# A change to a kernel

A Trainium2 kernel in raw Bass. Each change is traced through the code before it is run; then its result is given, and at the end why.

## The inputs

From the reference program:

~~~python
D_MODEL = 1024
BATCH = 1
SEQ = 2048
DEPTH = 1
DEC_BATCH = 8
DEC_SEQ = 4
PAST_LEN = 4096
PAGE_SIZE = 128
R_HEADS = 8
R_HEAD_DIM = 64
R_WIDTH = R_HEADS * R_HEAD_DIM
DECAY_RANK = 64
ICLR_RANK = 64
SHIFT_WIDTH = 3 * R_WIDTH + DECAY_RANK + ICLR_RANK
GN_EPS = 64e-5
A_HEADS = 8
A_KV_HEADS = 2
A_HEAD_DIM = 64
A_WIDTH = A_HEADS * A_HEAD_DIM
A_GROUP = A_HEADS // A_KV_HEADS
KV_WIDTH = A_KV_HEADS * A_HEAD_DIM
IDX_HEADS = 8
IDX_DIM = 32
TOPK_MAX = 256
Q_BLOCK = 128
PLE_DIM = 256
RMS_EPS = 1e-6
SPLITS = (SHIFT_WIDTH, R_WIDTH, A_WIDTH, KV_WIDTH, KV_WIDTH, IDX_HEADS * IDX_DIM, IDX_DIM, IDX_HEADS, A_WIDTH, D_MODEL, D_MODEL)
N_IN_COLS = SHIFT_WIDTH + R_WIDTH + 2 * A_WIDTH + 2 * KV_WIDTH + IDX_HEADS * IDX_DIM + IDX_DIM + IDX_HEADS + 2 * D_MODEL
kernel_name = "rwkv7_dsa_gated_hybrid_step"
_drawn_inputs = setup_inputs
def setup_inputs(seed: int = 0) -> dict:
    key = jax.random.key(seed)
    ks = jax.random.split(key, 32)
    f32 = jnp.float32
    nrm = lambda i, shape, scale: jax.random.normal(ks[i], shape, f32) * scale
    n_pages = PAST_LEN // PAGE_SIZE
    n_used = DEC_BATCH * n_pages
    n_phys = (n_used * 5) // 4
    perm = jax.random.permutation(ks[0], n_phys)
    page_table = perm[:n_used].reshape(DEC_BATCH, n_pages).astype(jnp.int32)
    return {
        'x_prompt': nrm(1, (BATCH, SEQ, D_MODEL), 1.0),
        'x_sample': nrm(2, (DEC_BATCH, DEC_SEQ, D_MODEL), 1.0),
        'p_prompt': nrm(3, (DEPTH, BATCH, SEQ, PLE_DIM), 1.0),
        'p_sample': nrm(4, (DEPTH, DEC_BATCH, DEC_SEQ, PLE_DIM), 1.0),
        'state_rwkv': nrm(5, (DEPTH, DEC_BATCH, R_HEADS, R_HEAD_DIM, R_HEAD_DIM), 0.5),
        'state_shift': nrm(6, (DEPTH, DEC_BATCH, SHIFT_WIDTH), 1.0),
        'cache_kv': nrm(7, (DEPTH, n_phys, PAGE_SIZE, 2, A_KV_HEADS, A_HEAD_DIM), 1.0),
        'cache_idx_k': nrm(8, (DEPTH, n_phys, PAGE_SIZE, IDX_DIM), 1.0),
        'page_table': page_table,
        'g_pre': 1.0 + nrm(9, (DEPTH, D_MODEL), 0.1),
        'w_in': nrm(10, (DEPTH, D_MODEL, N_IN_COLS), D_MODEL ** -0.5),
        'mu_shift': jax.random.uniform(ks[11], (DEPTH, SHIFT_WIDTH), f32),
        'w0': nrm(12, (DEPTH, R_WIDTH), 0.5),
        'w2': nrm(13, (DEPTH, DECAY_RANK, R_WIDTH), DECAY_RANK ** -0.5),
        'a0': nrm(14, (DEPTH, R_WIDTH), 0.1),
        'a2': nrm(15, (DEPTH, ICLR_RANK, R_WIDTH), ICLR_RANK ** -0.5),
        'k_k': 1.0 + nrm(16, (DEPTH, R_WIDTH), 0.1),
        'k_a': 1.0 + nrm(17, (DEPTH, R_WIDTH), 0.1),
        'r_k': nrm(18, (DEPTH, R_HEADS, R_HEAD_DIM), 0.1),
        'lnx_g': 1.0 + nrm(19, (DEPTH, R_WIDTH), 0.1),
        'lnx_b': nrm(20, (DEPTH, R_WIDTH), 0.01),
        'w_out_rwkv': nrm(21, (DEPTH, R_WIDTH, D_MODEL), R_WIDTH ** -0.5),
        'w_out_dsa': nrm(22, (DEPTH, A_WIDTH, D_MODEL), A_WIDTH ** -0.5),
        'w_out': nrm(23, (DEPTH, D_MODEL, D_MODEL), D_MODEL ** -0.5),
        'g_post': 1.0 + nrm(24, (DEPTH, D_MODEL), 0.1),
        'w_ple': nrm(25, (DEPTH, PLE_DIM, D_MODEL), PLE_DIM ** -0.5),
        'w_ple_gate': nrm(26, (DEPTH, D_MODEL, D_MODEL), D_MODEL ** -0.5),
    }
def setup_inputs(seed=0):
    import zlib
    import numpy as np
    out = dict(_drawn_inputs(seed))
    spreads = {}
    factors = {'k_k': 2.72, 'lnx_b': 8.0}
    for name, (base, spread) in spreads.items():
        noise = np.random.default_rng([zlib.crc32(name.encode()), seed]).standard_normal(out[name].shape)
        drawn = base * np.exp(spread * noise) if base else spread * noise
        out[name] = __import__('jax').numpy.asarray(drawn.astype(out[name].dtype))
    for name, factor in factors.items():
        out[name] = (out[name] * factor).astype(out[name].dtype)
    return out
~~~

## The kernel

This version passes the check below. Parts that the changes do not touch are left out, as marked.

~~~python
import concourse.bass as bass
import concourse.mybir as mybir
import numpy as np
from contextlib import ExitStack
F32 = mybir.dt.float32
BF16 = mybir.dt.bfloat16
I32 = mybir.dt.int32
U8 = mybir.dt.uint8
ALU = mybir.AluOpType
ACT = mybir.ActivationFunctionType
AX = mybir.AxisListType
D, T, PL = 1024, 2048, 256
SB, ST, PAST, PAGE = 8, 4, 4096, 128
NS = SB * ST
RH, HD, RW, SHIFT = 8, 64, 512, 1664
AH, KVH, G = 8, 2, 4
# ... lines 17 to 19 left out
P = 128
KD = D // P
NT = T // P
TG = T // 512
HT_W = T + NS
CG, CW = 5, HT_W // 5
# ... lines 26 to 48 left out
        self.eng, self.sem, self.n = eng, sem, 0
# ... lines 50 to 63 left out
class Stage:
# ... lines 65 to 69 left out
    def __exit__(self, *a):
        done = self.ctx.__exit__(*a)
# ... lines 72 to 74 left out
    def sb(self, name, shape, dt=F32):
        return self.ctx.enter_context(self.nc.sbuf_tensor(f"{self.name}_{name}", shape, dt))
    def ps(self, name, shape=(P, 512), dt=F32):
        return self.ctx.enter_context(self.nc.psum_tensor(f"{self.name}_{name}", list(shape), dt))
    def sem(self, name):
        self.used.append(self.nc.alloc_semaphore(f"{self.name}_{name}"))
# ... lines 81 to 90 left out
NA, NBB = len(A_BLOCKS), len(B_BLOCKS)
# ... lines 92 to 103 left out
    for _, _, width in index_units():
        for _ in range(2):
# ... lines 106 to 110 left out
def stage_front(nc, t, k, h_t, z_t, z_s, w_idx, w_idx_s, scores, part):
    NPG = PAST // PAGE
    NPH = t["cache_idx_k"].shape[1]
    with Stage(nc, "fro") as s:
# ... lines 115 to 138 left out
        wcol, sel = s.sb("wcol", [P, 2]), s.sb("sel", [P, 2, NS])
# ... lines 140 to 149 left out
        ssq_ok, rms_ok, rstd_ok, scaled, turned, put = (s.sem(n) for n in ("ssq_ok", "rms_ok", "rstd_ok", "scaled", "turned", "put"))
# ... lines 151 to 174 left out
        def load_w(eng, dst, j, sem):
            col, width = block_columns(j)
# ... lines 177 to 289 left out
        def _(pe):
# ... lines 291 to 307 left out
            for g in range(CG):
                pe.wait_ge(put, 2 * min(NT + 1, -(-CW * (g + 1) // P)))
                for i, j in enumerate(A_BLOCKS):
                    e, width = NA * g + i, block_columns(j)[1]
# ... lines 312 to 405 left out
        def _(act):
# ... lines 407 to 422 left out
            def evict(e, j, g):
                width = block_columns(j)[1]
# ... lines 425 to 477 left out
            for u, (b, sl, width) in enumerate(index_units()):
                for four in range(2):
                    for r in range(4):
# ... lines 481 to 483 left out
                        act.activation(rel[m % 8][:, 0:width], wk[m % 6][:, 0:width], ACT.Relu).then_inc(relued, 1)
# ... lines 485 to 487 left out
            total = CG * (NA + NBB)
            for i in range(3):
                act.wait_ge(stored[i], 16 * len(range(i, total, 3)))
        @block.vector
        def _(dve):
# ... lines 493 to 498 left out
            def invert(n):
                m = size(n)
                dve.wait_ge(rms_ok, n + 1)
                dve.reciprocal(rstd[0:m, n:n + 1], rms[0:m, n:n + 1]).then_inc(rstd_ok, 1)
            invert(0)
            for n in range(NT + 1):
# ... lines 505 to 507 left out
                dve.wait_ge(turned, n + 1)
# ... lines 509 to 539 left out
            for g in range(2):
                dve.tensor_scalar(sel[:, g, :], sel[:, g, :], wcol[:, g:g + 1], None, ALU.mult).then_inc(sel_ok, 1)
# ... lines 542 to 619 left out
            def mask(sc, n, th, left):
                chain.link(dve.tensor_scalar(tie[:, 0:n], sc, th, None, ALU.is_equal))
                chain.link(dve.tensor_tensor_scan(rank[:, 0:n], tie[:, 0:n], tie[:, 0:n], 0.0, ALU.add, ALU.max))
                chain.link(dve.scalar_tensor_tensor(tie[:, 0:n], rank[:, 0:n], left, tie[:, 0:n], ALU.is_le, ALU.mult))
                chain.link(dve.scalar_tensor_tensor(sc, sc, th, tie[:, 0:n], ALU.is_gt, ALU.add))
                chain.link(dve.tensor_scalar(sc, sc, -1.0, -LOW, ALU.add, ALU.mult))
# ... lines 626 to 646 left out
class RwkvFeatures:
# ... lines 648 to 696 left out
    def inverse_norm(self, dve, it):
        dve.wait_ge(self.f_sqrt, it + 1)
        dve.reciprocal(self.norm[:, :, :], self.norm[:, :, :]).then_inc(self.f_inv, 1)
# ... lines 700 to 718 left out
    def squash(self, act, it):
        act.wait_ge(self.f_xs, it + 1)
        act.activation(self.tza[0:64, :], self.xs[0:64, 12, :], ACT.Tanh).then_inc(self.f_tanh, 1)
        act.activation(self.tza[64:P, :], self.xs[64:P, 12, :], ACT.Copy).then_inc(self.f_tanh, 1)
# ... lines 723 to 752 left out
class GroupNorm:
    def __init__(self, s, k, m):
        self.k, self.m = k, m
        E = [P, 4, m]
        self.y, self.ysq, self.mean, self.gate, self.gth, self.bias = (
            s.sb("g_" + n, E) for n in ("y", "ysq", "mean", "gate", "gth", "bias"))
# ... lines 759 to 773 left out
    def half_tanh(self, act, it, zg):
        act.activation(self.gth[:, :, :], zg, ACT.Tanh, scale=0.5).then_inc(self.g_th, 1)
        act.wait_ge(self.g_th, it + 1)
        act.activation(self.gth[:, :, :], self.gth[:, :, :], ACT.Copy, scale=0.5).then_inc(self.g_half, 1)
# ... lines 778 to 783 left out
    def silu(self, dve, it, zg):
        dve.wait_ge(self.g_half, it + 1)
        dve.scalar_tensor_tensor(self.gate[:, :, :], self.gth[:, :, :], 0.5, zg, ALU.add, ALU.mult).then_inc(self.g_sil, 1)
# ... lines 787 to 791 left out
    def inverse(self, dve, it):
        dve.wait_ge(self.g_std, it + 1)
        dve.reciprocal(self.mean[:, :, :], self.mean[:, :, :]).then_inc(self.g_inv, 1)
    def add_bias(self, eng, it, bonus):
        eng.tensor_tensor(self.bias[:, :, :], bonus, self.par("lnx_b"), ALU.add).then_inc(self.g_bias, 1)
    def finish(self, eng, it, out):
        y = self.y[:, :, :]
        eng.wait_ge(self.g_inv, it + 1)
        eng.tensor_tensor(y, y, self.mean[:, :, :], ALU.mult).then_inc(self.g_n, 1)
        eng.wait_ge(self.g_n, it + 1)
        eng.tensor_tensor(y, y, self.par("lnx_g"), ALU.mult).then_inc(self.g_g, 1)
        eng.wait_ge(self.g_g, it + 1)
        eng.wait_ge(self.g_bias, it + 1)
        eng.tensor_tensor(y, y, self.bias[:, :, :], ALU.add).then_inc(self.g_b, 1)
        eng.wait_ge(self.g_b, it + 1)
        eng.wait_ge(self.g_sil, it + 1)
        eng.tensor_tensor(out, y, self.gate[:, :, :], ALU.mult).then_inc(self.g_out, 1)
# ... lines 809 to 812 left out
def stage_rwkv(nc, t, k, z_t, y_t):
    C = 32
    NC = P // C
    BLK = 2 * NC
    with Stage(nc, "rwk") as s:
        E = [P, 4, P]
# ... lines 819 to 825 left out
        zg = [s.sb(f"zg{i}", E) for i in range(2)]
# ... lines 827 to 832 left out
        kb, kbz = (s.sb(n, [P, 2, 4, P]) for n in ("kb", "kbz"))
# ... lines 834 to 850 left out
        y_2, g_th, gate, y_out = (s.sb(n, E) for n in ("y_2", "g_th", "gate", "y_out"))
# ... lines 852 to 856 left out
        x1_ok, pm_ok, mixed, tanhed, kr_ok, squared, k_summed, clamped = (
            s.sem(n) for n in ("x1_ok", "pm_ok", "mixed", "tanhed", "kr_ok", "squared", "k_summed", "clamped"))
# ... lines 859 to 878 left out
        h_w0, h_a0, h_ka, c_ka, _, h_b = (half[:, i, :] for i in range(6))
# ... lines 880 to 900 left out
        def _(sp):
            sp.dma_start(w2a2[0:64, :], t["w2"][0]).then_inc(loaded, 16)
            sp.dma_start(w2a2[64:P, :], t["a2"][0]).then_inc(loaded, 16)
            for m in range(NT + 4):
# ... lines 905 to 915 left out
                if e >= 0:
                    if e >= 2:
                        sp.wait_ge(gate_ok, e - 1)
                    sp.dma_start(zg[e % 2][:, :, :], g_rows[:, :, e * P + 1:e * P + 1 + P]).then_inc(zg_in[e % 2], 16)
# ... lines 920 to 928 left out
        def _(pool):
# ... lines 930 to 959 left out
            def receptance(m):
# ... lines 961 to 964 left out
                pool.tensor_tensor(rk[:, :, :], xs[m % 2][:, 0:4, :], kb[:, 0, :, :], ALU.mult).then_inc(rk_ok, 1)
# ... lines 966 to 979 left out
            def put_out(e):
# ... lines 981 to 984 left out
                pool.tensor_tensor(y_out[:, :, :], y_2[:, :, :], gate[:, :, :], ALU.mult).then_inc(y_out_ok, 1)
# ... lines 986 to 1015 left out
        def _(pe):
            def low_rank(m):
                pe.wait_ge(tanhed, m + 1)
# ... lines 1019 to 1085 left out
            def square(m, r):
# ... lines 1087 to 1094 left out
                for b in range(BLK):
                    for p in range(4):
                        w = rows(p)
                        if r == 0:
                            src, at = low[w, b, :], slice(64 * b, 64 * b + C)
                        elif r < 4:
                            src, at = ta[r % 2][w, b, :, :].rearrange("p i c -> p (i c)"), slice(64 * b, 64 * b + 64)
                        else:
                            src, at = ta[r % 2][w, b, 1, :], slice(64 * b + C, 64 * b + 64)
# ... lines 1104 to 1173 left out
            for n in ROUNDS:
                loop, inverse, features = there(n), there(n + 1), there(n + 2)
# ... lines 1176 to 1233 left out
        def _(act):
# ... lines 1235 to 1244 left out
            def squash(m):
# ... lines 1246 to 1248 left out
                act.activation(tza[:, :], xs[m % 2][0:64, 12, :], ACT.Tanh).then_inc(tanhed, 1)
# ... lines 1250 to 1295 left out
            def spread_norms(m):
# ... lines 1297 to 1299 left out
                act.activation(rnb[:, :, :], nrm[:, :, None].to_broadcast([P, 8, HD]), ACT.Copy).then_inc(rnb_ok, 1)
            def take_values(m):
# ... lines 1302 to 1304 left out
                act.activation(v_tok[m % 3][:, :, :], xx[:, 0, :].rearrange("p (c f) -> p c f", c=NC), ACT.Copy).then_inc(v_ok, 1)
            def take_keys(m):
# ... lines 1307 to 1309 left out
                act.activation(k_tok[m % 2][:, :, :], xx[:, 1, :].rearrange("p (c f) -> p c f", c=NC), ACT.Copy).then_inc(k_ok, 1)
            def take_rates(m):
                act.wait_ge(b_turned, m + 1)
                act.activation(b_tok[m % 2][:, :, :], xx[:, 1, :].rearrange("p (c f) -> p c f", c=NC), ACT.Copy, scale=-0.5).then_inc(b_ok, 1)
# ... lines 1314 to 1317 left out
            def take_bonus(m):
# ... lines 1319 to 1321 left out
                act.activation(flat(bs[:, :, :]), xx[:, 0, :], ACT.Copy, scale=0.5).then_inc(bs_ok, 1)
            def take_q(n, c):
                m = NC * n + c
                act.wait_ge(q_ok, m + 1)
                act.activation(q_tok[m % 2][:, :, :], qy[:, :, 0:64], ACT.Copy).then_inc(q_copied, 1)
            def take_y(n, c):
# ... lines 1328 to 1331 left out
                act.activation(y_tok[n % 2][:, c, :, :], qy[:, :, 128:192], ACT.Copy).then_inc(y_copied, 1)
# ... lines 1333 to 1340 left out
            def gate_tanh(e):
# ... lines 1342 to 1344 left out
                act.activation(g_th[:, :, :], zg[e % 2][:, :, :], ACT.Tanh, scale=0.5).then_inc(gth_ok, 1)
            act.wait_ge(set_up, 1)
            for n in ROUNDS:
                loop, inverse, features, inputs, norm = there(n), there(n + 1), there(n + 2), there(n + 3), there(n - 1)
# ... lines 1349 to 1403 left out
            act.activation(s_out[:, :, :], xx[0:HD, 0, :].rearrange("p (a c) -> p a c", a=4), ACT.Copy).then_inc(s_copied, 1)
        @block.vector
        def _(dve):
# ... lines 1407 to 1447 left out
            def invert(m):
                dve.wait_ge(rooted, m + 1)
                dve.reciprocal(nrm[:, :], nrm[:, :]).then_inc(inverted, 1)
            def unit_key(m):
# ... lines 1452 to 1460 left out
                dve.scalar_tensor_tensor(kb[:, 1, :, :], th_a[:, :, :], 1.0, kk[:, :, :], ALU.add, ALU.mult).then_inc(kka_ok, 1)
            def mixed_key(m):
# ... lines 1463 to 1465 left out
                dve.tensor_tensor(kb[:, 0, :, :], xs[m % 2][:, 4:8, :], mix[:, :, :], ALU.mult).then_inc(kx_ok, 1)
# ... lines 1467 to 1481 left out
            def mask(m):
                dve.wait_ge(grammed, m + 1)
                if m >= 2:
                    dve.wait_ge(y_ok, NC * (m - 1))
                for e in range(2):
                    dve.tensor_tensor(gram[m % 2][:, e, :, :, :, :].rearrange("p c i a t -> p c (i a t)"),
                                      zz[:, e, :].rearrange("p (c t) -> p c t", c=NC), mask4[:, None, :].to_broadcast([P, NC, P]), ALU.mult)\
                       .then_inc(masked, 1)
# ... lines 1490 to 1540 left out
            def invert_y(e):
                dve.wait_ge(dev_ok, e + 1)
                dve.reciprocal(y_var[:, :], y_var[:, :]).then_inc(idev_ok, 1)
# ... lines 1544 to 1555 left out
            def gate_y(e):
# ... lines 1557 to 1559 left out
                dve.scalar_tensor_tensor(gate[:, :, :], g_th[:, :, :], 1.0, zg[e % 2][:, :, :], ALU.add, ALU.mult).then_inc(gate_ok, 1)
            for n in ROUNDS:
                loop, inverse, features, inputs, norm = there(n), there(n + 1), there(n + 2), there(n + 3), there(n - 1)
# ... lines 1563 to 1622 left out
class MergeWeights:
    def __init__(self, nc, t, ctx):
        def sb(name, shape):
            return ctx.enter_context(nc.sbuf_tensor(name, shape, F32, side="right"))
# ... lines 1627 to 1631 left out
    def load(self, eng):
        for w, name in ((self.wr, "w_out_rwkv"), (self.wd, "w_out_dsa"), (self.wo, "w_out"), (self.wp, "w_ple"),
                        (self.wg, "w_ple_gate")):
            eng.dma_start(w[:, :, :], self.t[name][0].rearrange("(c p) d -> p c d", p=P)).then_inc(self.in_sbuf, 16)
        eng.dma_start(self.g_post[:, :], self.t["g_post"].to_broadcast([P, D])).then_inc(self.in_sbuf, 16)
def stage_merge(nc, t, k, z_t, z_s, y_t, y_s, weights):
    GROUPS = [(2 * g, 2 * g + 1) for g in range(7)] + [(14, NT), (15,)]
    SAMPLE = NT
    ORDER = [q for g in GROUPS for q in g]
    NG = len(GROUPS)
    W = 2 * P
    with Stage(nc, "mrg") as s:
# ... lines 1644 to 1650 left out
        sq, x2, th, y = s.sb("sq", [P, D], BF16), s.sb("x2", [P, D]), s.sb("th", [P, D]), s.sb("y", [P, D])
# ... lines 1652 to 1657 left out
        o_ok, sq_ok, rms_ok, inv_ok, half, n_ok, x2_ok = (s.sem(n) for n in ("o_ok", "sq_ok", "rms_ok", "inv_ok", "half", "n_ok", "x2_ok"))
# ... lines 1659 to 1675 left out
        def beside(i):
            for g, tiles in enumerate(GROUPS):
                if ORDER[i] in tiles and g + 1 < NG:
                    at, n = tiles.index(ORDER[i]), KD // len(tiles)
# ... lines 1680 to 1776 left out
        def _(act):
# ... lines 1778 to 1790 left out
            for i, tile in enumerate(ORDER):
# ... lines 1792 to 1804 left out
                act.activation(p_t[:, :, 0:n], pw[:, 0:2 * n].rearrange("p (c n) -> p c n", c=2), ACT.Copy).then_inc(p_c, 1)
# ... lines 1806 to 1808 left out
                act.activation(x_t[:, :, 0:n], pg[:, 0:KD * n].rearrange("p (c n) -> p c n", c=KD), ACT.Copy).then_inc(xt_c, 1)
# ... lines 1810 to 1814 left out
                act.activation(th[0:n, :], pg[0:n, :], ACT.Tanh, scale=0.5).then_inc(th_ok, 1)
        @block.vector
        def _(dve):
# ... lines 1818 to 1834 left out
            def give(i):
# ... lines 1836 to 1838 left out
                dve.scalar_tensor_tensor(th[0:n, :], th[0:n, :], 1.0, pw[0:n, :], ALU.add, ALU.mult).then_inc(s_ok, 1)
# ... lines 1840 to 1842 left out
                dve.scalar_tensor_tensor(y[0:n, :], th[0:n, :], 0.5, x2[0:n, :], ALU.mult, ALU.add).then_inc(out_ok, 1)
# ... lines 1844 to 1846 left out
            for i, tile in enumerate(ORDER):
# ... lines 1848 to 1852 left out
                dve.reciprocal(rstd[0:n, 1:2], rstd[0:n, 0:1]).then_inc(inv_ok, 1)
                dve.wait_ge(inv_ok, i + 1)
# ... lines 1855 to 1868 left out
def stage_rwkv_sample(nc, t, k, z_s, y_s, weights):
    with Stage(nc, "rws") as s:
        sc = nc.dram_tensor("rws_sc", [SB * RH, 6 * ST * HD], F32).ap()
# ... lines 1872 to 1875 left out
        before = s.sb("before", [SB, SHIFT])
        prev, cur = s.sb("prev", [P, 13, NS]), s.sb("cur", [P, 13, NS])
        zg = s.sb("zg", [P, 4, NS])
# ... lines 1879 to 1889 left out
        ld, st_in, ready, shifted, shift_c, turned, tok_ok, sc_ok, q_in, stepped, yt_ok, y_in, yturn, outs = (
            s.sem(n) for n in ("ld", "st_in", "ready", "shifted", "shift_c", "turned", "tok_ok", "sc_ok", "q_in", "stepped",
# ... lines 1892 to 1926 left out
        E = [P, 32, HD]
# ... lines 1928 to 1942 left out
        def _(pe):
# ... lines 1944 to 1955 left out
            for i, (n, p, src) in enumerate(quantities()):
                if i >= 4:
                    pe.wait_ge(tok_ok, i - 3)
                pe.transpose(pb[0:NS, 512 * (i % 4):512 * (i % 4) + P], src, k.ident[:, :]).then_inc(turned, 1)
# ... lines 1960 to 1966 left out
        def _(act):
# ... lines 1968 to 1971 left out
            for i, (n, p, _) in enumerate(quantities()):
                act.wait_ge(turned, i + 1)
# ... lines 1974 to 1981 left out
        def _(dve):
# ... lines 1983 to 1990 left out
            dve.tensor_copy(by_seq(zg[:, :, :]), z_s[:, Z_GR:Z_GR + 4, :, 1:5]).then_inc(packed, 1)
# ... lines 1992 to 2029 left out
def stage_sample_bias(nc, t, k, part, bias):
    QK = PAST // 4
    with Stage(nc, "sbi") as s:
# ... lines 2033 to 2036 left out
        def _(dve):
            chain = Chain(dve, step)
            at = [slice(NS * g, NS * g + NS) for g in range(4)]
# ... lines 2040 to 2051 left out
def stage_sample_attend(nc, t, k, z_s, bias, y_s):
    NPG = PAST // PAGE
    NPH = t["cache_kv"].shape[1]
    BUFS = 3
    GP = NPG // 4
    SHARE = (slice(0, 3), slice(3, 6), slice(6, 8))
    with Stage(nc, "sat") as s:
        table = s.sb("table", [1, SB * NPG], I32)
        kv = [s.sb(f"kv{i}", [P, NPG, 2 * P]) for i in range(BUFS)]
        kt = s.sb("kt", [P, NPG, P])
        qd, qf, sel = s.sb("qd", [P, SB, 4, NS]), s.sb("qf", [P, SB, ST, KVH, G]), s.sb("sel", [P, SB * ST, AH])
        v_new = s.sb("v_new", [ST, SB, P])
        prob, prob_n = [s.sb(f"prob{i}", [P, GP, 4, 32]) for i in range(2)], [s.sb(f"prob_n{i}", [P, ST]) for i in range(2)]
        pt, pt_n = s.sb("pt", [P, GP, P]), s.sb("pt_n", [ST, P])
# ... lines 2066 to 2070 left out
        zg, th, gate = s.sb("zg", [P, 4, NS]), s.sb("th", [P, 4, NS]), s.sb("gate", [P, 4, NS])
        ps, tp, po, end = s.ps("ps", [P, 4, 512]), s.ps("tp", [P, 1024]), s.ps("po"), s.ps("end")
        tab_in, vn_in, made, set_up, step = s.sem("tab_in"), s.sem("vn_in"), s.sem("made"), s.sem("set_up"), s.sem("step")
        kv_in = [[s.sems(f"kv_in{i}{g}", 3) for g in range(4)] for i in range(BUFS)]
        turned, biased, scored, peaked, exped, exp_n, flipped, flip_n, copied, weighed, kept = (
            s.sem(n) for n in ("turned", "biased", "scored", "peaked", "exped", "exp_n", "flipped", "flip_n", "copied", "weighed", "kept"))
        m_turned, peak_ok, spread, w_ok, all_w, joined, o_ok, o_turned, tanhed, gated = (
            s.sem(n) for n in ("m_turned", "peak_ok", "spread", "w_ok", "all_w", "joined", "o_ok", "o_turned", "tanhed", "gated"))
# ... lines 2079 to 2082 left out
        def load_pages(eng, b, who):
            i, mine = b % BUFS, SHARE[who]
            if b >= BUFS:
                eng.wait_ge(weighed, b - BUFS + 1)
                eng.wait_ge(turned, 4 * (b - BUFS) + 4)
            for g in range(4):
                at = [GP * g + a for a in range(mine.start, mine.stop)]
# ... lines 2090 to 2107 left out
        def _(pe):
            def weigh(b):
                i = b % BUFS
                pe.wait_ge(exped, b + 1)
                pe.wait_ge(exp_n, b + 1)
                if b:
                    pe.wait_ge(kept, b)
                pe.transpose(po[0:ST, 256:256 + P], prob_n[b % 2][:, :], k.ident[:, :]).then_inc(flip_n, 1)
                for x in range(GP):
                    last = pe.transpose(tp[:, P * x:P * x + P], prob[b % 2][:, x, :, :].rearrange("p k i -> p (k i)"), k.ident[:, :])
                    if x % 4 == 3:
                        last.then_inc(flipped, 1)
                pe.wait_ge(copied, 3 * b + 3)
                for x in range(GP):
                    for g in range(4):
                        pe.matmul(po[rows(g), 0:P], pt[:, x, rows(g)], kv[i][:, GP * g + x, P:2 * P], start=(x == 0),
                                  stop=(x == GP - 1 and g < 3), skip_group_check=True)
                pe.matmul(po[rows(3), 0:P], pt_n[:, rows(3)], v_new[:, b, :], start=False, stop=True, skip_group_check=True)\
                  .then_inc(weighed, 1)
            pe.wait_ge(set_up, 1)
            pe.wait_ge(vn_in, 16)
            for b in range(SB):
# ... lines 2130 to 2132 left out
                for n in range(4):
                    for g in range(4):
                        last = pe.matmul(ps[rows(g), n, 0:257], sel[rows(g), ST * b:ST * b + ST, :].rearrange("p t h -> p (t h)"),
                                         bias[rows(g), n, :], start=True, stop=False, skip_group_check=True)
                last.then_inc(biased, 1)
                if b:
                    weigh(b - 1)
                pe.wait_ge(biased, b + 1)
                for g in range(4):
                    pe.wait_ge(turned, 4 * b + g + 1)
                    for f in range(4):
                        for n in range(4):
                            pe.matmul(ps[rows(g), n, 0:256], qd[rows(n), b, f, :], kt[rows(n), GP * g:GP * g + GP, 32 * f:32 * f + 32],
                                      start=False, stop=(f == 3), skip_group_check=True)
                for n in range(ST):
                    last = pe.matmul(ps[rows(3), n, 256:257], qf[:, b, :, :, :].rearrange("p t v g -> p (t v g)"), z_s[:, Z_K, b, 1 + n:2 + n],
                                     start=False, stop=True, skip_group_check=True)
                last.then_inc(scored, 1)
            weigh(SB - 1)
            pe.wait_ge(peaked, SB)
            pe.transpose(end[0:SB, 0:P], most[:, :], k.ident[:, :]).then_inc(m_turned, 1)
            pe.wait_ge(peak_ok, 2)
            pe.matmul(end[:, 256:256 + SB], peaks[:, :, :].rearrange("b g q -> b (g q)"), k.ident[0:SB, 0:SB], start=True, stop=True)\
              .then_inc(spread, 1)
# ... lines 2157 to 2162 left out
            for b in range(SB):
                last = pe.transpose(po[:, NS * b:NS * b + NS], o_2[:, b, :, :].rearrange("q e d -> q (e d)"), k.ident[0:NS, 0:NS])
            last.then_inc(o_turned, 1)
        @block.scalar
        def _(act):
# ... lines 2168 to 2171 left out
            act.activation(th[:, :, :], zg[:, :, :], ACT.Tanh, scale=0.5).then_inc(tanhed, 1)
            for b in range(SB):
                act.wait_ge(peaked, b + 1)
                act.activation(prob[b % 2][:, :, :, :].rearrange("p x k i -> p k x i"), ps[:, :, 0:256].rearrange("p k (x i) -> p k x i", i=32),
                               ACT.Exp, bias=less[:, b:b + 1], scale=float(HD ** -0.5), accum_out=sum_a[:, b:b + 1]).then_inc(exped, 1)
                act.activation(prob_n[b % 2][:, :], ps[:, :, 256:257].rearrange("p k o -> p (k o)"), ACT.Exp, bias=less[:, b:b + 1],
                               scale=float(HD ** -0.5), accum_out=sum_b[:, b:b + 1]).then_inc(exp_n, 1)
                act.wait_ge(flip_n, b + 1)
                if b:
                    act.wait_ge(weighed, b)
                act.activation(pt_n[:, :], po[0:ST, 256:256 + P], ACT.Copy).then_inc(copied, 1)
                for h in range(2):
                    act.wait_ge(flipped, 2 * b + h + 1)
                    act.activation(pt[:, 4 * h:4 * h + 4, :].rearrange("p x c -> p (x c)"), tp[:, 512 * h:512 * h + 512], ACT.Copy).then_inc(copied, 1)
# ... lines 2186 to 2190 left out
        def _(dve):
            chain = Chain(dve, step)
            chain.mark(dve.tensor_copy(zg[:, :, :].rearrange("p j (b c) -> p j b c", c=ST), z_s[:, Z_GA:Z_GA + 4, :, 1:5]))
            chain.mark(dve.memset(qf[:], 0.0))
            chain.mark(dve.memset(qd[:], 0.0))
            for g in range(4):
                one = k.ident[rows(g), rows(g)]
                chain.mark(dve.tensor_copy(sel[rows(g), :, :], one[:, :, None].to_broadcast([32, NS, AH])))
                chain.mark(dve.tensor_copy(same[rows(g), :], one))
            chain.catch_up()
            for h in range(AH):
                v_, e = h // G, h % 2
                chain.mark(dve.tensor_copy(qf[64 * v_:64 * v_ + 64, :, :, v_, h % G], z_s[64 * e:64 * e + 64, Z_Q + h // 2, :, 1:5]))
                for f in range(2):
                    chain.mark(dve.tensor_copy(qd[0:32, :, 2 * v_ + f, h::AH], z_s[64 * e + 32 * f:64 * e + 32 * f + 32, Z_Q + h // 2, :, 1:5]))
# ... lines 2206 to 2214 left out
            def keep(b):
                dve.wait_ge(weighed, b + 1)
                dve.tensor_copy(parts[:, b, :], po[:, 0:P]).then_inc(kept, 1)
            for b in range(SB):
                for g in range(4):
# ... lines 2220 to 2223 left out
                    dve.transpose(kt[:, GP * g:GP * g + GP, :], kv[b % BUFS][:, GP * g:GP * g + GP, 0:P]).then_inc(turned, 1)
# ... lines 2225 to 2227 left out
                chain.link(dve.tensor_reduce(most[:, b:b + 1], ps[:, :, 0:257], AX.XY, ALU.max))
# ... lines 2229 to 2234 left out
            dve.wait_ge(spread, 1)
# ... lines 2236 to 2243 left out
            dve.wait_ge(tanhed, 1)
            dve.scalar_tensor_tensor(gate[:, :, :], th[:, :, :], 1.0, zg[:, :, :], ALU.add, ALU.mult).then_inc(gated, 1)
            dve.wait_ge(joined, 1)
            dve.reciprocal(inv[:, :], end[0:NS, 0:SB]).then_inc(o_ok, 1)
# ... lines 2248 to 2256 left out
            dve.wait_ge(gated, 1)
            for e in range(2):
                w = slice(64 * e, 64 * e + 64)
                chain.link(dve.tensor_tensor(y_s[1][w, :, :].rearrange("p a (b c) -> p a b c", c=ST),
                                             po[w, 0:SB * NS].rearrange("p (b c a e) -> p a b c e", b=SB, c=ST, e=2)[:, :, :, :, e],
                                             gate[w, :, :].rearrange("p a (b c) -> p a b c", c=ST), ALU.mult))
def attend_plan():
    pairs = [(n // 4, n % 4) for n in range(4 * NT)]
    slices = []
    slice_no = {}
    for n, (b, _) in enumerate(pairs):
        for sl in range(b // 4 + 1):
            slice_no[n, sl] = len(slices)
            slices.append((n, sl, 512 if sl < b // 4 else P * (b % 4 + 1)))
    units = []
    first_unit, last_unit = {}, {}
    for n, (b, hh) in enumerate(pairs):
        mine = [("turn", n, u) for u in range((b + 2) // 2)]
        if hh == 3:
            mine.insert(1, ("flip", n, 0))
            mine.insert(min(3, len(mine)), ("spread", n, 0))
        first_unit[n] = len(units)
        units += mine
        last_unit[n] = len(units) - 1
    by_vector = []
    for kind, n, u in units:
        nu = (pairs[n][0] + 2) // 2
        by_vector.append(kind != "turn" or (n % 2 == 0 if nu == 1 else 5 * u < 2 * nu))
    return pairs, slices, slice_no, units, first_unit, last_unit, by_vector
def stage_attend(nc, t, k, z_t, scores, y_t):
    with Stage(nc, "att") as s:
        AHEAD = 2
# ... lines 2289 to 2294 stand in the diff
        qt = [s.sb(f"qt{i}", [P, 4, P]) for i in range(2)]
        zg = [s.sb(f"zg{i}", [P, 4, P]) for i in range(2)]
# ... lines 2297 to 2311 stand in the diff
        turned, weighed, copied_v, copied_a = (s.sem(n) for n in ("turned", "weighed", "copied_v", "copied_a"))
        inv_ok, tanhed, gated, y_done, stored = s.sem("inv_ok"), s.sem("tanhed"), s.sem("gated"), s.sem("y_done"), s.sems("stored", 2)
        sel_step, sel_ok = s.sem("sel_step"), s.sem("sel_ok")
        block = s.block()
        scale = float(HD ** -0.5)
        q_rows = z_t[Z_Q:Z_Q + 4].rearrange("j (e d) c -> d (j e) c", e=2)
        g_rows = z_t[Z_GA:Z_GA + 4].rearrange("j (e d) c -> d (j e) c", e=2)
        y_rows = y_t[1].rearrange("j (e d) c -> d (j e) c", e=2)
        def slices_at(n, pos):
            if n + AHEAD >= NP:
                return []
# ... lines 2323 to 2328 stand in the diff
        @block.sync
        def _(sp):
            sp.dma_start(kt[:, :], z_t[Z_K, :, 1:1 + T]).then_inc(kv_in, 16)
            sp.dma_start(v[:, :, :], t["kv_prompt"].rearrange("l b (n p) a h d -> p (l b n) a (h d)", p=P)[:, :, 1, :])\
              .then_inc(kv_in, 16)
            for b in range(NT):
                cols = slice(b * P + 1, b * P + 1 + P)
                if b >= 2:
                    sp.wait_ge(scored, slice_no[4 * (b - 2) + 3, (b - 2) // 4] + 1)
                for e in range(2):
                    sp.dma_start(qt[b % 2][64 * e:64 * e + 64, :, :], q_rows[:, 4 * e:4 * e + 4, cols]).then_inc(q_in[b % 2], 16)
                if b >= 2:
                    sp.wait_ge(gated, b - 1)
                for e in range(2):
                    sp.dma_start(zg[b % 2][64 * e:64 * e + 64, :, :], g_rows[:, 4 * e:4 * e + 4, cols]).then_inc(zg_in[b % 2], 16)
        @block.gpsimd
        def _(pool):
            chain = Chain(pool, sel_step)
            chain.link(pool.memset(sel[:, :, :], 0.0))
            view = sel[:, :, :].rearrange("p h (v d) -> p h v d", v=2)
            pool.affine_select(out=view, in_=view, compare_op=ALU.not_equal, fill=1.0, base=0,
                               pattern=[[-1, 4], [-4, 2], [0, 64]], channel_multiplier=1).then_inc(sel_ok, 1)
            for b in range(NT):
                cols = slice(b * P, b * P + P)
                pool.wait_ge(y_done, b + 1)
                for e in range(2):
                    pool.dma_start(y_rows[:, 4 * e:4 * e + 4, cols], y_out[b % 2][64 * e:64 * e + 64, :, :]).then_inc(stored[b % 2], 16)
            for i in range(2):
                pool.wait_ge(stored[i], 32 * (NT // 2))
        @block.tensor
        def _(pe):
            def score(n, sl):
                b, hh = pairs[n]
                z = slice_no[n, sl]
# ... lines 2363 to 2373 stand in the diff
                pe.wait_ge(copied_v if by_vector[i] else copied_a, copy_no[i])
            def turn(i):
                _, n, u = units[i]
                if u == 0:
# ... lines 2378 to 2394 stand in the diff
                b, hh = pairs[n]
                copied(i)
                if hh == 0 and u == 0 and b >= 2:
                    pe.wait_ge(y_done, b - 1)
# ... lines 2399 to 2416 stand in the diff
                        flip(i)
# ... lines 2418 to 2431 stand in the diff
        @block.scalar
        def _(act):
            def exp(n):
                b, hh = pairs[n]
                act.wait_ge(topped, n + 1)
                if hh == 0 and b >= 2:
                    act.wait_ge(inv_ok, b - 1)
                for e in range(2):
                    row = seen[n % 3][e][:, 0:P * (b + 1)]
                    act.activation(row, row, ACT.Exp, bias=shift[n % 3][:, e:e + 1], scale=scale,
                                   accum_out=total[b % 2][:, 4 * e + hh:4 * e + hh + 1]).then_inc(expd, 1)
            exp(0)
            for n in range(NP):
                b, hh = pairs[n]
                if n + 1 < NP:
                    exp(n + 1)
                if hh == 0:
                    act.wait_ge(zg_in[b % 2], 32 * (b // 2) + 32)
                    if b:
                        act.wait_ge(gated, b)
                    act.activation(th[:, :], zg[b % 2][:, :, :].rearrange("p a c -> p (a c)"), ACT.Tanh, scale=0.5).then_inc(tanhed, 1)
                for i in range(first_unit[n], last_unit[n] + 1):
# ... lines 2454 to 2460 stand in the diff
                b, _ = pairs[n]
                z = slice_no[n, sl]
                width = slices[z][2]
                dve.wait_ge(scored, z + 1)
                if sl == 0 and n >= 3:
# ... lines 2466 to 2472 stand in the diff
                    return
                dve.wait_ge(s_read, 2 * z + 2)
# ... lines 2475 to 2516 stand in the diff
    z_t = nc.dram_tensor("z_t", [NB, P, T + 1], F32).ap()
    y_t = nc.dram_tensor("y_t", [2, 4, P, T], F32).ap()
    with ExitStack() as ctx:
        k = Constants()
        def const(name, shape, dt=F32):
            return ctx.enter_context(nc.sbuf_tensor(name, shape, dt))
        k.ident, k.identb, k.heads = const("ident", [P, P]), const("identb", [P, P], BF16), const("heads", [P, P])
        k.causal = const("causal", [P, 896], BF16)
        k.m_lt, k.m_le, k.m_gt = const("m_lt", [P, P]), const("m_le", [P, P]), const("m_gt", [P, P])
        k.s_lt, k.s_le, k.s_gt = const("s_lt", [P, P]), const("s_le", [P, P]), const("s_gt", [P, P])
        k.chunk_start = const("chunk_start", [P, 512])
        k.eps, k.gn_eps = const("eps", [P, 1]), const("gn_eps", [P, 1])
        k.param, k.one_ka = const("param", [P, NPAR]), const("one_ka", [P, 4])
        w_idx, w_idx_s = const("w_idx", [P, NT * IH]), const("w_idx_s", [NS, IH])
        z_s = const("z_s", [P, NB, SB, ST + 1])
        y_s = const("y_s0", [P, 4, NS]), const("y_s1", [P, 4, NS])
        model, wide = ExitStack(), ExitStack()
        h_t = model.enter_context(nc.sbuf_tensor("h_t", [P, KD, HT_W], F32, side="right"))
        part = wide.enter_context(nc.sbuf_tensor("part", [P, LQ], F32))
        scores = wide.enter_context(nc.sbuf_tensor("scores", [P, SCORE_W], F32))
        stage_front(nc, t, k, h_t, z_t, z_s, w_idx, w_idx_s, scores, part)
# ... lines 2538 to 2554 left out
def kernel(**inputs):
# ... lines 2556 to 2561 left out
    for name in INS:
        a = np.ascontiguousarray(inputs[name])
        arrays[f"in_{name}"] = a
        t[name] = nc.dram_tensor(f"in_{name}", a.shape, mb.dt.from_np(a.dtype), kind="ExternalInput").ap()
    for name, shape in OUTS:
        t[name] = nc.dram_tensor(f"out_{name}", shape, mb.dt.from_np(np.dtype("float32")), kind="ExternalOutput").ap()
# ... lines 2568 to 2570 left out
~~~

## The check

Each version is built for the chip and then run in the instruction-level simulator with its race detector on. The run must end, and the outputs must be finite and agree with the reference within bounds. A version can fail by a data race, a semaphore race, a deadlock, NaN or inf, wrong values, a read of memory that it has not written, or a refusal by the build. The simulator fills memory that was never written with NaN and refuses most reads of bytes that still belong to an earlier tile.

## Change 1, to the kernel above

~~~diff
--- before.py
+++ after.py
@@ -2289,6 +2289,13 @@
         pairs, slices, slice_no, units, first_unit, last_unit, by_vector = attend_plan()
         NP = len(pairs)
         copy_no = [sum(1 for w in by_vector[:i + 1] if w == by_vector[i]) for i in range(len(units))]
+        groups = [[0]]
+        for i in range(1, len(units)):
+            if len(groups[-1]) < 4 and units[i][1] - units[groups[-1][0]][1] <= 1:
+                groups[-1].append(i)
+            else:
+                groups.append([i])
+        group_no = {i: j for j, group in enumerate(groups) for i in group}
         turn_no = [sum(1 for x in units[:i + 1] if x[0] == "turn") for i in range(len(units))]
         kt = s.sb("kt", [P, T])
         v = s.sb("v", [P, NT, P])
@@ -2297,15 +2304,15 @@
         th, gate, gate2 = s.sb("th", [P, 4 * P]), s.sb("gate", [P, 4 * P]), s.sb("gate2", [P, 4 * P])
         y_out = [s.sb(f"y_out{i}", [P, 4, P]) for i in range(2)]
         seen = [[s.sb(f"seen{i}{e}", [P, T]) for e in range(2)] for i in range(3)]
-        prob_t = [s.sb(f"prob_t{i}", [P, 512]) for i in range(4)]
+        prob_t = [s.sb(f"prob_t{i}", [P, 512]) for i in range(8)]
         top = [s.sb(f"top{i}", [P, 2, TG]) for i in range(3)]
         most = [s.sb(f"most{i}", [P, 2]) for i in range(3)]
         shift = [s.sb(f"shift{i}", [P, 2]) for i in range(3)]
         total = [s.sb(f"total{i}", [P, AH]) for i in range(2)]
         inverse, inv_t = s.sb("inverse", [P, AH]), s.sb("inv_t", [AH, P])
         sel = s.sb("sel", [AH, 4, P])
-        ps = [[s.ps(f"ps{i}{e}") for e in range(2)] for i in range(2)]
-        pt = [s.ps(f"pt{i}") for i in range(2)]
+        ps = [s.ps(f"ps{e}") for e in range(2)]
+        pt = [s.ps(f"pt{i}") for i in range(4)]
         po = [s.ps(f"po{i}") for i in range(2)]
         kv_in, q_in, zg_in = s.sem("kv_in"), s.sems("q_in", 2), s.sems("zg_in", 2)
         scored, s_read, reduced, topped, expd = (s.sem(n) for n in ("scored", "s_read", "reduced", "topped", "expd"))
@@ -2323,6 +2330,8 @@
             m = last_unit[n] - first_unit[n] + 1
             count = pairs[n + AHEAD][0] // 4 + 1
             return [sl for sl in range(count) if sl * m // count == pos]
+        def slices_beside(group):
+            return [(units[i][1] + AHEAD, sl) for i in group for sl in slices_at(units[i][1], i - first_unit[units[i][1]])]
         def blocks_of(n, u):
             b = pairs[n][0]
             return [kb for kb in (2 * u, 2 * u + 1) if kb <= b]
@@ -2363,11 +2372,11 @@
                 width = slices[z][2]
                 if sl == 0 and hh == 0:
                     pe.wait_ge(q_in[b % 2], 32 * (b // 2) + 32)
-                if z >= 2:
-                    pe.wait_ge(s_read, 2 * (z - 1))
+                if z:
+                    pe.wait_ge(s_read, 2 * z)
                 for e in range(2):
                     w = slice(64 * e, 64 * e + 64)
-                    last = pe.matmul(ps[z % 2][e][:, 0:width], qt[b % 2][w, hh, :], kt[w, 512 * sl:512 * sl + width],
+                    last = pe.matmul(ps[e][:, 0:width], qt[b % 2][w, hh, :], kt[w, 512 * sl:512 * sl + width],
                                      start=True, stop=True)
                 last.then_inc(scored, 1)
             def copied(i):
@@ -2378,17 +2387,17 @@
                     pe.wait_ge(expd, 2 * n + 2)
                 for e in range(2):
                     for a, kb in enumerate(blocks_of(n, u)):
-                        last = pe.transpose(pt[i % 2][:, 256 * e + P * a:256 * e + P * a + P], seen[n % 3][e][:, P * kb:P * kb + P],
+                        last = pe.transpose(pt[i % 4][:, 256 * e + P * a:256 * e + P * a + P], seen[n % 3][e][:, P * kb:P * kb + P],
                                             k.ident[:, :])
                 last.then_inc(turned, 1)
             def flip(i):
                 _, n, _ = units[i]
                 pe.wait_ge(inv_ok, n // 4 + 1)
-                pe.transpose(pt[i % 2][0:AH, 0:P], inverse[:, :], k.ident[:, :]).then_inc(turned, 1)
+                pe.transpose(pt[i % 4][0:AH, 0:P], inverse[:, :], k.ident[:, :]).then_inc(turned, 1)
             def spread(i, flipped):
                 copied(flipped)
                 for hh in range(4):
-                    last = pe.matmul(pt[i % 2][:, P * hh:P * hh + P], sel[:, hh, :], inv_t[:, :], start=True, stop=True)
+                    last = pe.matmul(pt[i % 4][:, P * hh:P * hh + P], sel[:, hh, :], inv_t[:, :], start=True, stop=True)
                 last.then_inc(turned, 1)
             def weigh(i):
                 _, n, u = units[i]
@@ -2399,18 +2408,18 @@
                 for a, kb in enumerate(blocks_of(n, u)):
                     for e in range(2):
                         last = pe.matmul(po[b % 2][64 * e:64 * e + 64, P * hh:P * hh + P], v[:, kb, 64 * e:64 * e + 64],
-                                         prob_t[i % 4][:, 256 * e + P * a:256 * e + P * a + P], start=(kb == 0), stop=(kb == b))
+                                         prob_t[i % 8][:, 256 * e + P * a:256 * e + P * a + P], start=(kb == 0), stop=(kb == b))
                 last.then_inc(weighed, 1)
             pe.wait_ge(kv_in, 32)
             pe.wait_ge(sel_ok, 1)
             for n in range(AHEAD):
                 score(n, 0)
             flipped = 0
-            for n in range(NP):
-                for i in range(first_unit[n], last_unit[n] + 1):
+            for j, group in enumerate(groups):
+                for i in group:
                     kind = units[i][0]
-                    if i >= 2:
-                        copied(i - 2)
+                    if i >= 4:
+                        copied(i - 4)
                     if kind == "turn":
                         turn(i)
                     elif kind == "flip":
@@ -2418,14 +2427,20 @@
                         flipped = i
                     else:
                         spread(i, flipped)
-                    for sl in slices_at(n, i - first_unit[n]):
-                        score(n + AHEAD, sl)
-                    if i and units[i - 1][0] == "turn":
-                        weigh(i - 1)
-            weigh(len(units) - 1) if units[-1][0] == "turn" else None
+                slices_left = slices_beside(group)
+                to_weigh = [i for i in groups[j - 1] if units[i][0] == "turn"] if j else []
+                while slices_left or to_weigh:
+                    if slices_left:
+                        score(*slices_left.pop(0))
+                    for _ in range(2):
+                        if to_weigh:
+                            weigh(to_weigh.pop(0))
+            for i in groups[-1]:
+                if units[i][0] == "turn":
+                    weigh(i)
         def room_in_prob_t(eng, i):
-            if i >= 4 and units[i - 4][0] == "turn":
-                eng.wait_ge(weighed, turn_no[i - 4])
+            if i >= 8 and units[i - 8][0] == "turn":
+                eng.wait_ge(weighed, turn_no[i - 8])
         def halves(ap, i):
             _, n, u = units[i]
             return ap.rearrange("p (e c) -> p e c", e=2)[:, :, 0:P * len(blocks_of(n, u))]
@@ -2454,7 +2469,7 @@
                     if not by_vector[i]:
                         act.wait_ge(turned, i + 1)
                         room_in_prob_t(act, i)
-                        act.activation(halves(prob_t[i % 4][:, :], i), halves(pt[i % 2][:, :], i), ACT.Copy).then_inc(copied_a, 1)
+                        act.activation(halves(prob_t[i % 8][:, :], i), halves(pt[i % 4][:, :], i), ACT.Copy).then_inc(copied_a, 1)
         @block.vector
         def _(dve):
             def mask(n, sl):
@@ -2466,7 +2481,7 @@
                     dve.wait_ge(turned, last_unit[n - 3] + 1)
                 c = score_slice(b) + 512 * sl
                 for e in range(2):
-                    dve.tensor_tensor_reduce(seen[n % 3][e][:, 512 * sl:512 * sl + width], ps[z % 2][e][:, 0:width],
+                    dve.tensor_tensor_reduce(seen[n % 3][e][:, 512 * sl:512 * sl + width], ps[e][:, 0:width],
                                              scores[:, c:c + width], 1.0, -3.4e38, ALU.add, ALU.max,
                                              accum_out=top[n % 3][:, e, sl:sl + 1]).then_inc(s_read, 1)
                 if sl < b // 4:
@@ -2475,42 +2490,58 @@
                 dve.tensor_reduce(most[n % 3][:, :], top[n % 3][:, :, 0:sl + 1], AX.X, ALU.max).then_inc(reduced, 1)
                 dve.wait_ge(reduced, n + 1)
                 dve.tensor_scalar(shift[n % 3][:, :], most[n % 3][:, :], -scale, None, ALU.mult).then_inc(topped, 1)
+            def spread_of(b):
+                return max(copy_no[i] for i in range(first_unit[4 * b + 3], last_unit[4 * b + 3] + 1) if units[i][0] == "spread")
             def finish(b):
                 dve.wait_ge(weighed, turn_no[last_unit[4 * b + 3]])
-                dve.wait_ge(copied_v, max(copy_no[i] for i in range(first_unit[4 * b + 3], last_unit[4 * b + 3] + 1)
-                                          if units[i][0] == "spread"))
+                dve.wait_ge(copied_v, spread_of(b))
                 if b >= 2:
                     dve.wait_ge(stored[b % 2], 32 * (b // 2))
                 dve.scalar_tensor_tensor(y_out[b % 2][:, :, :].rearrange("p a c -> p (a c)"), po[b % 2][:, :], 0.5, gate2[:, :],
                                          ALU.mult, ALU.mult).then_inc(y_done, 1)
+            def copy(i):
+                _, n, _ = units[i]
+                b, hh = pairs[n]
+                if i == first_unit[n]:
+                    if hh == 3:
+                        dve.wait_ge(expd, 2 * n + 2)
+                        dve.reciprocal(inverse[:, :], total[b % 2][:, :]).then_inc(inv_ok, 1)
+                    if hh == 1:
+                        dve.wait_ge(tanhed, b + 1)
+                        if b:
+                            dve.wait_ge(copied_v, spread_of(b - 1))
+                        dve.scalar_tensor_tensor(gate[:, :], th[:, :], 1.0, zg[b % 2][:, :, :].rearrange("p a c -> p (a c)"),
+                                                 ALU.add, ALU.mult).then_inc(gated, 1)
+                kind = units[i][0]
+                if by_vector[i]:
+                    dve.wait_ge(turned, i + 1)
+                if kind == "flip":
+                    dve.tensor_copy(inv_t[:, :], pt[i % 4][0:AH, 0:P]).then_inc(copied_v, 1)
+                elif kind == "spread":
+                    dve.wait_ge(gated, b + 1)
+                    dve.tensor_tensor(gate2[:, :], pt[i % 4][:, :], gate[:, :], ALU.mult).then_inc(copied_v, 1)
+                elif by_vector[i]:
+                    room_in_prob_t(dve, i)
+                    dve.tensor_copy(halves(prob_t[i % 8][:, :], i), halves(pt[i % 4][:, :], i)).then_inc(copied_v, 1)
             for n in range(AHEAD):
                 mask(n, 0)
-            for n in range(NP):
-                b, hh = pairs[n]
-                if hh == 3:
-                    dve.wait_ge(expd, 2 * n + 2)
-                    dve.reciprocal(inverse[:, :], total[b % 2][:, :]).then_inc(inv_ok, 1)
-                if hh == 1:
-                    dve.wait_ge(tanhed, b + 1)
-                    dve.scalar_tensor_tensor(gate[:, :], th[:, :], 1.0, zg[b % 2][:, :, :].rearrange("p a c -> p (a c)"),
-                                             ALU.add, ALU.mult).then_inc(gated, 1)
-                for i in range(first_unit[n], last_unit[n] + 1):
-                    kind = units[i][0]
-                    if by_vector[i]:
-                        dve.wait_ge(turned, i + 1)
-                    if kind == "flip":
-                        dve.tensor_copy(inv_t[:, :], pt[i % 2][0:AH, 0:P]).then_inc(copied_v, 1)
-                    elif kind == "spread":
-                        dve.wait_ge(gated, b + 1)
-                        dve.tensor_tensor(gate2[:, :], pt[i % 2][:, :], gate[:, :], ALU.mult).then_inc(copied_v, 1)
-                    elif by_vector[i]:
-                        room_in_prob_t(dve, i)
-                        dve.tensor_copy(halves(prob_t[i % 4][:, :], i), halves(pt[i % 2][:, :], i)).then_inc(copied_v, 1)
-                    for sl in slices_at(n, i - first_unit[n]):
-                        mask(n + AHEAD, sl)
-                    if i == first_unit[n] and hh == 0 and b:
-                        finish(b - 1)
-            finish(NT - 1)
+            done = 0
+            for j, group in enumerate(groups):
+                beside = slices_beside(group)
+                for i in group[0:2]:
+                    copy(i)
+                for at in beside[0:1]:
+                    mask(*at)
+                for i in group[2:]:
+                    copy(i)
+                for at in beside[1:]:
+                    mask(*at)
+                while done < NT - 1 and group_no[last_unit[4 * done + 3]] + 1 <= j:
+                    finish(done)
+                    done += 1
+            while done < NT:
+                finish(done)
+                done += 1
 class Constants:
     pass
 def build(nc, t):
~~~

### Trace

1. Hunks in diff order.
 - `groups` and `group_no`: units packed in fours, spanning at most two consecutive n.
 - `prob_t` 4 to 8 slots; `ps` 4 banks to 2; `pt` 2 banks to 4.
 - `slices_beside(group)`: the score slices of a group.
 - `score`: waits `s_read` for 2z and writes `ps[e]`.
 - `turn`, `flip`, `spread`: `pt[i % 4]`. `weigh`: `prob_t[i % 8]`.
 - PE loop: all units of a group, then scores mixed with the weighs of the previous group. Reuse wait is `copied(i - 4)`.
 - `room_in_prob_t`: distance 8.
 - ACT copy: new indices only, still walked per n.
 - DVE: `mask` reads `ps[e]`; new `spread_of`, `copy(i)`; new loop of two copies, one mask, remaining copies, remaining masks, then `finish`.

2. Space. PSUM held 4+2+2 tiles of [P,512] F32, each 2 KiB per partition. Now it holds 2+4+2 = 8, exactly the eight banks. SBUF grows by four tiles of 2048 bytes, 8 KiB. Of the printed attend tiles, kt 8, v 8, qt 4, zg 4, th/gate/gate2 6, y_out 4, seen 48 and prob_t 16 KiB give about 98 KiB; sel, inv_t and the small ones come on top. `SCORE_W`, `NB` and what the merge weights hold at that moment are left out, so the total cannot be formed.

3. Units from `attend_plan`. Block 0 has `(0+2)//2 = 1` turn per n. For n=3, `insert(1, flip)` gives [turn, flip]; `insert(min(3, 2), spread)` gives [turn, flip, spread].
 - Unit 0: n0 turn. Unit 1: n1 turn. Unit 2: n2 turn.
 - Units 3, 4, 5: n3 turn, flip, spread.
 - Unit 6: n4 turn. Unit 7: n5 turn.
 - `by_vector` with nu=1 is true for even n and for non-turns: units 0, 2, 4, 5 true; 1, 3 false. So `copy_no` on the vector side is 1 for unit 0, 2 for unit 2, 3 for unit 4, 4 for unit 5.

4. Groups. Start [0]. Unit 1: 1-0 ≤ 1, joins. Unit 2: 2-0 = 2, new group. Unit 3: 3-2 = 1, joins; 4 and 5 join. Unit 6: length is already 4, new group. So group 0 = [0,1] and group 1 = [2,3,4,5]. Flip and its spread sit in one group, after the second position.

5. Slices beside. For group 0, n=0 gives (2,0) and n=1 gives (3,0). For group 1:
 - Unit 2: n=2, m=1, count = pairs[4][0]//4+1 = 1, `0*1//1 == 0`, gives (4,0).
 - Unit 3: n=3, m=3, count 1, position 0, gives (5,0).
 - Units 4, 5: positions 1 and 2, nothing.
 Thus beside = [(4,0),(5,0)], with z = 4 and z = 5 in `slice_no`.

6. Start-up: does the single `ps` pair stall the first scores? PE issues score(0,0), then score(1,0), which waits `s_read` 2. DVE starts with `mask(0,0)` and `mask(1,0)`, and each does two increments. PE proceeds. `turn(0)` needs expd 2, which follows topped 1. `turn(1)` needs expd 4, fed by `exp(1)` at ACT's n=0. Nothing holds these.

7. Group 0 on both engines. After turns 0 and 1, PE reaches score(2,0), waiting `s_read` 4 (satisfied), then score(3,0), waiting `s_read` 6. DVE does copy(0) at turned 1. copy(1) has hh=1, so it waits tanhed 1; ACT gives that at n=0 before its unit loop, and `gate` is written. Then `mask(2,0)` waits scored 3, now available, and yields s_read 6. PE issues score(3,0); `mask(3,0)` follows at scored 4. `finish(0)` needs `group_no[last_unit[3]] + 1 <= 0`, that is 1+1 ≤ 0, false. Group 0 completes.

8. Group 1 on PE. The order is `turn(2)` (expd 6), `turn(3)` (expd 8), `flip(4)` (inv_ok 1, and `copied(0)` for the pt slot), then `copied(1)` for unit 5 and `spread(5, 4)`. Only after that whole inner loop does `slices_left` begin and `score(4,0)` get issued.
 `exp(2)` and `exp(3)` need topped 3 and 4, already given. ACT runs `exp(3)` at n=2 before reaching its unit 3 copy, so turns 2 and 3 proceed.

9. Group 1 on DVE. `for i in group[0:2]` does copy(2), waiting turned 3, making copied_v 2. copy(3) has hh=3 and i == first_unit, so it waits expd 8 and issues the reciprocal, inv_ok 1; unit 3 belongs to ACT. PE's flip can then run, turned 5.
 Next comes `for at in beside[0:1]: mask(*at)`, which is `mask(4,0)`. Its line is `dve.wait_ge(scored, z + 1)` with z = 4, a wait for 5. Only scores z = 0..3 have been issued, so scored is 4.

10. Question: can PE reach `score(4,0)` meanwhile? In `spread(5, 4)` the first line is `copied(flipped)`, with flipped = 4: `pe.wait_ge(copied_v if by_vector[i] else copied_a, copy_no[i])`, that is copied_v ≥ 3. The third increment is the `inv_t` copy in copy(4), and copy(4) stands in `for i in group[2:]`, behind `mask(4,0)`.
 The cycle is: DVE holds at scored 5 in front of copy(4); PE holds at copied_v 3 in front of score(4,0). Both streams are issued in order. The Trainium skill lets TensorE pull only weight loads ahead, while its matmuls keep program order, and VectorE's queue is strict FIFO. Neither can step around its wait.
 No other engine increments either semaphore: `scored` only comes from `score`, `copied_v` only from the DVE copies. The old order had score(4,0) right after unit 2 and mask(4,0) likewise, so the block is new.

11. Other places, briefly. PE's `copied(i - 4)` matches the four pt slots. For `prob_t`, weigh of unit i-8 is awaited, at least one full group behind. One `gate` buffer: the added wait `spread_of(b - 1)` closes rewriting before the gate2 product has read it. For `ps`, `s_read` 2z counts both halves of every earlier slice before a bank is overwritten, which also keeps PE's write and DVE's read of a bank apart. None of these fails before the stop in group 1.

12. Weighing. The cycle in steps 8 to 10 uses printed waits only and depends on no timing: it is met at group 1, in block 0 of `stage_attend`, on every schedule. A refusal for SBUF space would come earlier, but nothing printed shows one. The forecast is that the run stops there with PE waiting on `copied_v` 3 and DVE on `scored` 5.

Verdict before the run: it deadlocks (chance of passing: 2 in 100).

### Result

The version deadlocked.

~~~text
DeadlockException: Deadlock detected!
simulate(): machine quiescent with 30 timeline(s) still parked — deadlock:
  core 0 I-11088: parked on SemWait { wait: SyncWait { sync_type: semaphore, id: 105, ant_name: Some("att_scored"), wait_mode: sem_ge_imm, wait_value: Some(8), wait_reg: None }, receive_overhead_ns: 0 }
  core 0 I-11173: parked on SemWait { wait: SyncWait { sync_type: semaphore, id: 117, ant_name: Some("att_y_done"), wait_mode: sem_ge_imm, wait_value: Some(1), wait_reg: None }, receive_overhead_ns: 8 }
  core 0 I-11255: parked on SemWait { wait: SyncWait { sync_type: semaphore, id: 112, ant_name: Some("att_copied_v"), wait_mode: sem_ge_imm, wait_value: Some(3), wait_reg: None }, receive_overhead_ns: 29 }
  core 0 I-14710: parked on SemWait { wait: SyncWait { sync_type: semaphore, id: 108, ant_name: Some("att_topped"), wait_mode: sem_ge_imm, wait_value: Some(5), wait_reg: None }, receive_overhead_ns: 8 }
[cut]
~~~

## Trying a fix

Steps 8 to 10 found it: PE's `att_copied_v` 3 is `copied(flipped)`; DVE's `scored` 5 lies in the cut part, `att_scored` 8 being the sync queue's. Units 18 and 19 repeat it through `inv_ok`. Groups with a flip or spread need every copy before a mask.

~~~diff
--- before.py
+++ after.py
@@ -2529,9 +2529,10 @@
             for j, group in enumerate(groups):
                 beside = slices_beside(group)
-                for i in group[0:2]:
+                early = 2 if all(units[i][0] == "turn" for i in group) else len(group)
+                for i in group[0:early]:
                     copy(i)
                 for at in beside[0:1]:
                     mask(*at)
-                for i in group[2:]:
+                for i in group[early:]:
                     copy(i)
                 for at in beside[1:]:
~~~

With every copy first, `flip` gets `inv_ok` and `spread` gets `copied_v` before DVE waits for a score. Groups of turns alone keep the mask between copies, since their turns need only earlier groups' copies and masks. No count or space changes, and copies keep their order. The remaining risk is a race in the later blocks, which the early stop hid; the slot waits at distances 4 and 8 speak against one. Chance of passing: 88 in 100.

The patched version passed the check.

The pass confirms that the cycle is gone and that no further fault showed; the patched version was not run on a chip. It cures the fault. It gives up the early mask in groups holding a flip or spread, while groups of turns keep it. "need every copy before a mask" is too strong: in group 1, `copy(5)` could follow it, and unit 21's flip lies in an earlier group. No run tested units 18 and 19 alone.

## Why change 1 failed

The rule: a wait that stands in front of side work on one in-order engine must not depend on work that the other engine has put behind that same side work. It comes from the code, plus the skill pages: matmuls keep program order and VectorE is strict FIFO. Before the change both loops took the score slice and its mask unit by unit, at matching places. By that rule a chip would hang too (not run).

The trace in hindsight. The forecast was right, and step 10 decided it. PE's parked wait confirms its half; ACT parked on `topped` 5 fits `mask(4,0)` never finishing, and DVE on `scored` 5 stays inferred. Recounted and holding: units 3, 4, 5 of n = 3, group 1 of four units, z = 4, `scored` at 4, `turned` 5 after the flip, and 98 KiB for the tiles that step 2 sums. Step 2 left the SBUF total open because widths are left out; the result settles it, since the build went through and the run reached `stage_attend`. The trace stopped at group 1 and so did not reach block 2, where `inv_ok` for unit 19 stood behind a mask. The closures in step 11 were exercised only in part by the failing run: the reuse of `prob_t` and of `gate` lies in later groups, which it never reached. The patched version ran through them and passed.

To carry over. When work is regrouped on two in-order engines, write out both issue orders for each kind of group that holds a producer, its dependent and side work, and check that no side wait stands before work, a copy or any other instruction, which the other engine needs before it issues that side work.
